# A change to a kernel

A Trainium2 kernel in raw Bass. Each change is traced through the code before it is run; then its result is given, and at the end why.

## The inputs

From the reference program:

~~~python
D_MODEL = 1024
BATCH = 1
SEQ = 256
DEPTH = 2
GRID_W = 64
CTX_LEN = 256
EPS = 1e-6
NEG_INF = -1e30
D_A = 1024
K_A = 3
N_HEADS = 8
N_KV = 2
HEAD_DIM = 128
GROUP = N_HEADS // N_KV
Q_W = N_HEADS * HEAD_DIM
KV_W = N_KV * HEAD_DIM
WINDOW = 128
BLOCK = 128
ROPE_THETA = 10000.0
D_C = 1024
K_C = 4
LRU_BLOCKS = 8
LRU_BS = D_C // LRU_BLOCKS
LRU_C = 8.0
D_D = 1024
K_D = 31
N_BRANCH = 4
D_FF = -(-8 * D_MODEL // (3 * 256)) * 256
SPLIT_SIZES = (D_A, D_A, D_A, Q_W, KV_W, KV_W, D_C, D_C, D_D, D_D, N_BRANCH * D_MODEL)
N_IN = 3 * D_A + Q_W + 2 * KV_W + 2 * D_C + 2 * D_D + N_BRANCH * D_MODEL
kernel_name = 'hybrid_parallel_dit_block'
_drawn_inputs = setup_inputs
def setup_inputs(seed: int = 0) -> dict:
    key = jax.random.key(seed)
    ks = iter(jax.random.split(key, 40))
    f32 = jnp.float32
    def nrm(shape, scale):
        return jax.random.normal(next(ks), shape, f32) * scale
    u = jax.random.uniform(next(ks), (DEPTH, 2, D_C), f32, 0.9, 0.999)
    s = u ** (1.0 / LRU_C)
    lam = jnp.log(s) - jnp.log1p(-s)
    return {
        'x': nrm((BATCH, SEQ, D_MODEL), 1.0),
        'c': nrm((BATCH, D_MODEL), 1.0),
        'ctx': nrm((BATCH, CTX_LEN, D_MODEL), 1.0),
        'c_ctx': nrm((D_MODEL,), 1.0),
        'w_mod': nrm((DEPTH, D_MODEL, 6 * D_MODEL), 0.5 * D_MODEL ** -0.5),
        'b_mod': nrm((DEPTH, 6 * D_MODEL), 0.02),
        'g_mix': 1.0 + nrm((DEPTH, D_MODEL), 0.02),
        'w_in': nrm((DEPTH, D_MODEL, N_IN), D_MODEL ** -0.5),
        'conv_a': nrm((DEPTH, K_A, D_A), K_A ** -0.5),
        'sink': nrm((DEPTH, N_HEADS), 0.5),
        'conv_c': nrm((DEPTH, K_C, D_C), K_C ** -0.5),
        'conv_c_b': nrm((DEPTH, D_C), 0.02),
        'lru_wa': nrm((DEPTH, 2, LRU_BLOCKS, LRU_BS, LRU_BS), LRU_BS ** -0.5),
        'lru_ba': nrm((DEPTH, 2, D_C), 0.02),
        'lru_wx': nrm((DEPTH, 2, LRU_BLOCKS, LRU_BS, LRU_BS), LRU_BS ** -0.5),
        'lru_bx': nrm((DEPTH, 2, D_C), 0.02),
        'lru_lam': lam,
        'conv_d': nrm((DEPTH, K_D, D_D), K_D ** -0.5),
        'conv_d_b': nrm((DEPTH, D_D), 0.02),
        'ln_d_g': 1.0 + nrm((DEPTH, D_D), 0.02),
        'ln_d_b': nrm((DEPTH, D_D), 0.02),
        'w_a_out': nrm((DEPTH, D_A, D_MODEL), D_A ** -0.5),
        'w_b_out': nrm((DEPTH, Q_W, D_MODEL), Q_W ** -0.5),
        'w_c_out': nrm((DEPTH, D_C, D_MODEL), D_C ** -0.5),
        'w_d_out': nrm((DEPTH, D_D, D_MODEL), D_D ** -0.5),
        'w_out': nrm((DEPTH, D_MODEL, D_MODEL), D_MODEL ** -0.5),
        'g_ffn': 1.0 + nrm((DEPTH, D_MODEL), 0.02),
        'w_ffn_in': nrm((DEPTH, D_MODEL, 2 * D_FF), D_MODEL ** -0.5),
        'w_ffn_out': nrm((DEPTH, D_FF, D_MODEL), D_FF ** -0.5),
        'g_final': 1.0 + nrm((D_MODEL,), 0.02),
    }
def setup_inputs(seed=0):
    import zlib
    import numpy as np
    out = dict(_drawn_inputs(seed))
    spreads = {}
    factors = {'g_mix': 3.714,
     'sink': 8.0,
     'lru_ba': 48.656,
     'lru_bx': 37.798,
     'conv_d_b': 38.489,
     'ln_d_g': 64.0,
     'ln_d_b': 64.0,
     'g_ffn': 7.502,
     'g_final': 8.419,
     'conv_c_b': 3.563}
    for name, (base, spread) in spreads.items():
        noise = np.random.default_rng([zlib.crc32(name.encode()), seed]).standard_normal(out[name].shape)
        drawn = base * np.exp(spread * noise) if base else spread * noise
        out[name] = jnp.asarray(drawn.astype(out[name].dtype))
    for name, factor in factors.items():
        out[name] = (out[name] * factor).astype(out[name].dtype)
    return out
~~~

## The kernel

This version passes the check below. Parts that the changes do not touch are left out, as marked.

~~~python
from contextlib import ExitStack
import numpy as np
import concourse.bass as bass
from concourse import mybir
P = 128
F32 = mybir.dt.float32
F32R = mybir.dt.float32r
ALU = mybir.AluOpType
ACT = mybir.ActivationFunctionType
AX = mybir.AxisListType
ds = bass.ds
DEPTH = 2
# ... lines 13 to 20 left out
TAPS_A, TAPS_C, TAPS_D = 3, 4, 31
# ... lines 22 to 53 left out
for _name, _n in (("b_mod", 48), ("g_mix", 8), ("g_ffn", 8), ("conv_a", 24), ("conv_c", 32), ("conv_c_b", 8),
# ... lines 55 to 74 left out
    def __init__(self, sem, names, base=0):
        self.sem = sem
        self.names = names.split()
        self.base = base
    def at(self, n, name):
        return n * len(self.names) + (self.base + self.names.index(name) + 1)
def build(nc, stream, modw, lruw, xT, cT, prm, rope, consts, outT):
    with ExitStack() as ctx:
# ... lines 83 to 91 left out
        S = sb("S", KC * NT)
        G = sb("G", KC * GW)
# ... lines 94 to 102 left out
        MOD = sb("MOD", 2 * 48)
        AMP = sb("AMP", 2 * 2 * KC)
        CIN = sb("CIN", 2 * KC)
        SILC = sb("SILC", 32 * KC)
        SG = sb("SG", 2 * KC)
        LC = sb("LC", 2 * 16)
        LT = sb("LT", 5 * 16)
        EPST = sb("EPST", 2)
        WARM = sb("WARM", 1)
        BD2 = sb("BD2", KC)
        SM = sb("SM", 3 * 14)
        PS = ctx.enter_context(nc.psum_tensor("PS", [P, 8, 512], F32))
        HB = LT[:, 32:64]
        EPSC, EPS4 = EPST[:, 0:1], EPST[:, 1:2]
        IDENT, ONES, ROT = CST[:, 0:P], CST[:, P:2 * P], CST[:, 2 * P:3 * P]
        TRI = [CST[:, 3 * P:4 * P], CST[:, 4 * P:5 * P]]
        SEL = CST[:, 5 * P:5 * P + 2]
        COS, SIN = ROPE[:, 0:NX], ROPE[:, NX:2 * NX]
        def tmp(i, a=0, b=NT):
            return TMP[:, i * NT + a:i * NT + b]
        KT = [tmp(0), tmp(1)]
        VT = [[S[:, (4 + c // 2) * NT + (c % 2) * 256 + kv * P:(4 + c // 2) * NT + (c % 2) * 256 + kv * P + P]
               for c in range(4)] for kv in range(KVH)]
        PR = [tmp(4), PADA[:, 0:NT]]
        PT = [tmp(5), PADA[:, NT:2 * NT]]
        QS = [[S[:, (2 + s) * NT + q * P:(2 + s) * NT + q * P + P] for q in range(4)] for s in range(2)]
        MROW = [tmp(6, 0, NX), tmp(6, NX, NT)]
        ALT = [CD[:, 0:NT], tmp(2), CD[:, NT:2 * NT], tmp(3), tmp(5), tmp(6), PADA[:, 0:NT], PADA[:, NT:2 * NT]]
        KR = [CD[:, 4 * NT:5 * NT], CD[:, 5 * NT:6 * NT]]
        QR = [[S[:, (6 + t) * NT + s * NX:(6 + t) * NT + s * NX + NX] for t in range(2)] for s in range(2)]
        def lru(n, j, w=NT):
            if n == KC - 1 and j in (0, 2):
                return row(CD, KC - 2 + j // 2, w)
            return (ALT[j] if n % 2 else S[:, j * NT:(j + 1) * NT])[:, 0:w]
        def ctx_first(ap):
            return ap.rearrange("p (c t) -> p c t", c=2)[:, ::-1]
        def par(l, name, i=0, n=1):
            return PRM[:, ds(i + (l * NPRM + _cols[name]), n)] if not isinstance(i, int) else \
                PRM[:, l * NPRM + _cols[name] + i:l * NPRM + _cols[name] + i + n]
        def row(t, j, w=NT, a=0):
            return t[:, j * NT + a:j * NT + a + w] if isinstance(j, int) else t[:, ds(j * NT + a, w)]
        def lc(j, n, d):
            return LC[:, ds(n + (16 * j + 8 * d), 1)]
        def hb(n):
            return HB[:, n:n + 1]
        def bank(b, w=NT, a=0):
            return PS[:, b, a:a + w]
        def seqs(ap, c):
            return ap.rearrange("p (c t) -> p c t", c=c)
        def padded(j, c, shift=0):
            base = G[:, j * GW:j * GW + GW] if isinstance(j, int) else G[:, ds(j * GW, GW)]
            return base.rearrange("p (c t) -> p c t", c=2)[:, 0:c, PAD + shift:PAD + shift + NX]
        MOD_HOMES = [S[:, 0:SLAB], S[:, SLAB:2 * SLAB], RAW[:, SLAB:2 * SLAB], TMP[:, 2 * NT:6 * NT],
                     G[:, 0:SLAB], G[:, SLAB:2 * SLAB], CD[:, 0:SLAB], CD[:, SLAB:2 * SLAB]]
        MOD_ORDER = [j + h * (MOD_FIRST // 2) for j in range(MOD_FIRST // 2) for h in range(2)]
        SQUARES = [PADA[:, 0:NT], PADA[:, NT:2 * NT]]
        raw_loaded = [sem(f"raw_loaded{s}") for s in range(2)]
        hi_done = [sem(f"hi_done{s}") for s in range(2)]
        lo_done = [sem(f"lo_done{s}") for s in range(2)]
        tile_done = [sem(f"tile_done{s}") for s in range(2)]
        slab_out = [sem(f"slab_out{s}") for s in range(2)]
        mod_loaded = [sem(f"mod_loaded{s}") for s in range(2)]
        mod_used = [sem(f"mod_used{s}") for s in range(2)]
        mod_copied = [sem(f"mod_copied{s}") for s in range(2)]
        mod_cols = sem("mod_cols")
        in_loaded, par_loaded, lru_loaded = sem("in_loaded"), sem("par_loaded"), sem("lru_loaded")
        x_loaded, rope_loaded = [sem(f"x_loaded{j}") for j in range(2)], sem("rope_loaded")
        first_loaded = [sem(f"first_loaded{j}") for j in range(MOD_FIRST // 2)]
        table_set = sem("table_set")
        out_stored = sem("out_stored")
        eps_set, sigmoid_c, silu_c = sem("eps_set"), sem("sigmoid_c"), sem("silu_c")
        def stage_sems(l):
            a = {}
            def st(name, names=""):
                a[name] = Steps(sem(f"{name}_{l}"), names)
            def both(name, names, turns):
                a[name] = Steps(sem(name), names) if l == 0 else Steps(L[0][name].sem, names, turns * len(names.split()))
            st("lam_a", "abs exp")
            st("lam_v", "pos den inv z z2 p6 p5 p4 p3 p2 p1 p0 log sp c0 c1 hb")
            first = " ".join(f"m0_{p} m1_{p} a0_{p} a1_{p}" for p in range(KC // 2)) + " pad" if l == 0 else "m0 m1 a0 a1"
            st("mod_v", f"b2 {first} m2 m3 m4 m5 a2 a3")
# ... lines 184 to 191 stand in the diff
            st("ci_r", "b0 b1 h0 h1 rec y")
            st("ci_h", "zh")
            st("ci_l", "zl")
            st("ci_p", "gates")
            st("ac_a", "c" if l else "c zh")
            st("ac_v", "c0 c1 c2" if l else "g c0 c1 c2")
            st("cd")
            both("bz_h", "z", KC)
            both("bz_l", "z", KC)
            st("ab_a", "z0 z1")
            st("ab_v", "p0 l0 l1" if l else "e0 e1 p0 p1 l0")
            for nm in ("co", "ao", "do"):
                both(f"{nm}_a", "sg", KC)
            st("bo_a", "sg")
            both("ao_v", "t", KC)
            both("do_v", "t", KC)
            st("bo_v", "s")
            st("kv_a", "c0 v0 x0 x1")
            st("kv_v", "a0 a1 b0 s0 b1 s1")
            st("kv_p", "r0 r1")
            st("q_a", "c0 c1 x0 x1" if l == 0 else "c0 c1")
            st("q_v", "a0 b0 s0 b1 s1")
            st("q_p", "r0 r1")
            ctx_unit = l == 0
            st("di_qs")
            st("di_a", "p0 e0 p1 e1 t0 " + ("p2a p2 e2 " if ctx_unit else "") + "t1 " + ("t2 " if ctx_unit else "") + "zh th")
            st("di_v", "k0 m0 s0 n0 f0 k1 m1 s1 n1 f1 " + ("m2 s2 n2 f2 " if ctx_unit else "") + "d0 r0 q0 d1 r1 q1 "
               + ("d2 r2 q2a q2 " if ctx_unit else ""))
            st("di_s", " ".join(f"s{u}" for u in range(2 + ctx_unit)))
            st("di_p", " ".join(x for x, _ in ATTENTION[l] if x[0] in "to"))
            tiles = range(KC)
            st("ln_v", " ".join(["mu"] + [f"c{k}" for k in tiles] + ["rstd", "n0"]
                                + [f"n{k} s{k - 1}" for k in tiles if k > 0] + [f"s{KC - 1}"]))
            st("ln_a", " ".join([f"q{k}" for k in tiles] + ["rms"] + [f"g{k}" for k in tiles]))
            st("ln_p", "mean var")
            st("ln_h")
            st("ln_l")
            st("pad_v")
            st("ws_a")
            st("ws_v")
            for nm in ("wo", "fo"):
                st(f"{nm}_v", "x0")
            for f in range(len(FF_PARTS)):
                both(f"fi{f}_a", "sg zh", FF_PARTS[f])
                both(f"fi{f}_v", "p z", FF_PARTS[f])
            return a
        L = []
        for l in range(DEPTH):
            L.append(stage_sems(l))
        fin_a, fin_p, fin_v, fin_s = sem("fin_a"), sem("fin_p"), sem("fin_v"), sem("fin_s")
        block = ctx.enter_context(nc.Block())
        def all_out(e, l, stage):
            for s in range(2):
                e.wait_ge(slab_out[s], pair_base(l, stage) + 1)
        def read(e, l, stage):
            for s in range(2):
                e.wait_ge(tile_done[s], 2 * pair_base(l, stage))
        def out_of(e, l, stage, n):
            e.wait_ge(slab_out[n % 2], pair_base(l, stage) + n // 2 + 2)
        def residual_of(name):
            return "wo" if name == "w_out" else "fo"
        def seqs_of(l):
            return 2 if l == 0 else 1
        @block.sync
        def _(sp):
            def load(n, s):
                sp.dma_start(RAW[:, s * SLAB:(s + 1) * SLAB], slab_of(stream, n)).then_inc(raw_loaded[s], 16)
            def load_mod(n, s):
                sp.dma_start(CD[:, s * SLAB:(s + 1) * SLAB], slab_of(modw, n)).then_inc(mod_loaded[s], 16)
            def slab_of(t, n):
                return t[n] if isinstance(n, int) else t[ds(n, 1)]
            sp.dma_start(CIN[:, :], cT).then_inc(in_loaded, 16)
            sp.dma_start(CST[:, :], consts).then_inc(par_loaded, 16)
            sp.dma_start(PRM[:, :], prm).then_inc(par_loaded, 16)
            for j in range(2):
                part = slice(j * KC // 2 * NT, (j + 1) * KC // 2 * NT)
                sp.dma_start(X[:, part], xT[:, part]).then_inc(x_loaded[j], 16)
            load(0, 0)
            for j, n in enumerate(MOD_ORDER):
# ... lines 271 to 333 left out
        def _(pe):
# ... lines 335 to 426 left out
            def stage_and_sums(l, name, nk, before, after, nm, w, wo):
                b = pair_base(l, name)
                for n in range(4):
# ... lines 430 to 432 left out
                    slab(i + b, s, [(Z, wo), (Z, wo)], nk, before if n == 0 else None, slots,
                         halves=1 if in_order(l, name, i == 0) else 2,
                         columns_free=(L[l]["mod_v"].sem, L[l]["mod_v"].at(0, "m3")) if mods and n == 0 else None)
# ... lines 436 to 455 left out
            for p in range(MOD_FIRST // 2):
# ... lines 457 to 459 left out
                if p > 0:
                    pe.wait_ge(L[0]["mod_v"].sem, L[0]["mod_v"].at(0, f"m1_{p - 1}"))
# ... lines 462 to 468 left out
            for l in range(DEPTH):
                a = L[l]
                W = seqs_of(l) * NX
                if l > 0:
                    pe.wait_ge(a["mod_v"].sem, a["mod_v"].at(0, "m5"))
# ... lines 474 to 476 left out
                def gates(n):
                    pe.wait_ge(a["cf_v"].sem, a["cf_v"].at(n, "u3"))
# ... lines 479 to 482 left out
                    last.then_inc(a["ci_p"].sem, 1)
# ... lines 484 to 595 left out
                for k in range(KC):
                    last = mm(seqs(bank(5, W), seqs_of(l)), ONES, padded(k, seqs_of(l)), k == 0, k == KC - 1)
# ... lines 598 to 609 left out
                pe.wait_ge(a["mod_v"].sem, a["mod_v"].at(0, "m5"))
# ... lines 611 to 618 left out
        def _(act):
            def fn(out, in_, f, **kw):
                return nc.scalar.activation(out, in_, f, **kw)
# ... lines 622 to 637 left out
            def stage(l, name, body, some=None, rows_first=False):
# ... lines 639 to 654 left out
                lo, hi = some or (0, pairs - last)
                hi -= rows_first
                for start, end in [(lo, skip), (skip, hi)] if skip > lo else [(lo, hi)]:
                    with act.Fori(start, end) as i:
                        for s in range(2):
                            one(i, s, start=start)
                if rows_first:
                    for s in range(2):
                        one(hi, s, start=hi, high_first=s == 0)
                if last:
                    for s in range(2):
                        one(pairs - 1, s, more=False)
            def norm_squares(l, nm, w, tiles_):
                for k in tiles_:
                    fn(row(S, k, w) if k else bank(7, w), row(X, k, w), ACT.Square)\
                        .then_inc(L[l][nm + "_a"].sem if l < DEPTH else fin_a, 1)
            def stage_and_squares(l, name, after, nm, w):
                b, end = pair_base(l, name), (l, name) == (DEPTH - 1, STAGES[-1][0])
                mods, use, skip = MOD_IN.get((l, name), (0, 0, 0))
                table(ACT.Sqrt)
                for n in range(4):
                    i, s = n // 2, n % 2
                    for slot in range(mods):
                        mod_rows(slot, 2 * i + use + s)
                    if n < (2 if end else 3):
                        tiles(i + b, s)
                        high(i + b + 1, s)
                    first = L[l][residual_of(name) + "_v"]
                    act.wait_ge(first.sem, first.at(n, "x0"))
                    norm_squares(after, nm, w, range(2 * n, 2 * n + 1))
                    out_of(act, l, name, n)
                    norm_squares(after, nm, w, range(2 * n + 1, 2 * n + 2))
            def norm_root(l, nm, c_all):
                na, np_ = L[l][nm + "_a"].sem, L[l][nm + "_p"].sem
                act.wait_ge(np_, 1)
                fn(tmp(0, 0, c_all * NX), bank(7, c_all * NX), ACT.Sqrt, scale=1.0 / D, bias=EPSC).then_inc(na, 1)
            def norm_high(l, nm, shift, c_all, some=None):
                na, nv = L[l][nm + "_a"].sem, L[l][nm + "_v"].sem
                for k in some or range(KC):
                    for c in range(c_all):
                        act.wait_ge(nv, 1 + k * c_all + c + 1)
                        fn(row(HH, k, NX, c * NX), row(S, k, NX, c * NX) if some else bank(2 + 2 * (k % 2) + c, NX), ACT.Identity,
                           bias=MOD[:, c * 48 + shift + k:c * 48 + shift + k + 1]).then_inc(na, 1)
            def decay(l):
                if l > 0:
                    act.wait_ge(L[l - 1]["lam_v"].sem, len(L[l - 1]["lam_v"].names))
                ls = L[l]["lam_a"].sem
                fn(LT[:, 0:16], par(l, "lam", 0, 16), ACT.Abs).then_inc(ls, 1)
                act.wait_ge(ls, 1)
                fn(LT[:, 16:32], LT[:, 0:16], ACT.Exp, scale=-1.0).then_inc(ls, 1)
            act.wait_ge(in_loaded, 16)
            fn(SG[:, :], CIN[:, :], ACT.Sigmoid).then_inc(sigmoid_c, 1)
            act.wait_ge(par_loaded, 32)
            decay(0)
            for k in range(KC):
                act.wait_ge(x_loaded[k // (KC // 2)], 16)
                if k > 2:
                    act.wait_ge(L[0]["n1_s"].sem, k - 2)
                fn(SQUARES[k % 2] if k else tmp(1), row(X, k), ACT.Square).then_inc(L[0]["n1_a"].sem, 1)
            act.wait_ge(eps_set, 3)
            table(ACT.Sqrt)
            high(0, 0)
            norm_root(0, "n1", 2)
            for p in range(MOD_FIRST // 2):
                for s in range(2):
                    mod_rows(s, p)
                norm_high(0, "n1", 0, 2, range(2 * p, 2 * p + 2))
            for l in range(DEPTH):
                a = L[l]
                C = seqs_of(l)
                W = C * NX
                if l > 0:
                    norm_root(l, "n1", 2)
                    high(pair_base(l, "c_in"), 1)
                    norm_high(l, "n1", 0, 2)
                else:
                    high(0, 1)
                av, aa = a["ci_v"], a["ci_a"]
                ks = a["kv_a"]
                b = pair_base(l, "c_in")
                fa, fv = a["cf_a"], a["cf_v"]
                def front(n):
# ... lines 737 to 742 stand in the diff
                def roots(n):
                    for d in range(2):
                        act.wait_ge(aa.sem, aa.at(n, f"a{d}"))
                        fn(lru(n, 2 * d), lru(n, 4 + d), ACT.Sqrt).then_inc(a["ci_s"].sem, 1)
                def gelu(n):
                    s = n % 2
                    act.wait_ge(fv.sem, fv.at(n, "p"))
                    fn(seqs(tmp(4, 0, W), C), padded(n, C), ACT.Tanh, scale=GELU_C * GELU_A).then_inc(fa.sem, 1)
                def decays(n):
                    act.wait_ge(a["ci_p"].sem, n + 1)
                    if n > 1:
                        act.wait_ge(a["ci_l"].sem, n - 1)
                    for j, name in enumerate(("r", "i")):
                        for d in range(2):
                            out = lru(n, 2 * d + j)
                            fn(seqs(out, 2) if d else ctx_first(out), seqs(bank(4 + 2 * d + j), 2), ACT.Tanh, scale=0.5,
                               bias=hb(n + 16 * j + 8 * d)).then_inc(aa.sem, 1)
                    for d in range(2):
                        act.wait_ge(aa.sem, aa.at(n, f"r{d}"))
                        fn(lru(n, 4 + d), lru(n, 2 * d), ACT.Tanh, scale=lc(1, n, d), bias=lc(1, n, d)).then_inc(aa.sem, 1)
                    for d in range(2):
                        fn(lru(n, 6 + d), lru(n, 2 * d), ACT.Exp, scale=lc(0, n, d), bias=lc(0, n, d)).then_inc(aa.sem, 1)
                def z_high(n):
                    act.wait_ge(a["ci_r"].sem, a["ci_r"].at(n, "y"))
                    fn(row(ZH, n, W), lru(n, 5, W), ACT.Copy).then_inc(a["ci_h"].sem, 1)
                for n in range(KC):
                    s, m = n % 2, b + n // 2
                    front(n)
                    if n > 1:
                        roots(n - 2)
                    high(m + 1, s)
                    gelu(n)
                    if n > 0:
                        decays(n - 1)
                    if n > 1:
                        z_high(n - 2)
                b = pair_base(l, "kv")
                tiles(b, 0)
                for t in range(2):
                    fn(KR[t], bank(t), ACT.Copy).then_inc(*((slab_out[0], 1) if t else (ks.sem, 1)))
                act.wait_ge(slab_out[1], b + 1)
                high(b + 1, 0)
                roots(KC - 2)
                decays(KC - 1)
                z_high(KC - 2)
                act.wait_ge(a["ci_l"].sem, KC - 1)
                tiles(b, 1)
                for t in range(2):
                    fn(row(S, 4 + t), bank(2 + t), ACT.Copy).then_inc(*((slab_out[1], 1) if t else (ks.sem, 1)))
                high(b + 1, 1)
                roots(KC - 1)
                act.wait_ge(av.sem, av.at(KC - 1, "iu1"))
                act.wait_ge(ks.sem, ks.at(0, "c0"))
                out_of(act, l, "kv", 0)
                for t in range(2):
                    fn(KT[t][:, NX:NT], KR[t][:, NX:NT], ACT.Copy).then_inc(ks.sem, 1)
                def gate(which, at=0):
                    def body(n, s, m):
                        fn(tmp(at + s, 0, W), bank(2 * s, W), ACT.Sigmoid).then_inc(a[which + "_a"].sem, 1)
                    return body
                def q_in(n, s, m):
                    qs = a["q_a"].sem
                    for t in range(2):
                        fn(QR[s][t], bank(2 * s + t, NX), ACT.Copy).then_inc(qs, 1)
                    if l == 0:
                        for t in range(2):
                            fn(row(CD, 2 * n + t, NC, NX), bank(2 * s + t, NC, NX), ACT.Copy).then_inc(qs, 1)
                b = pair_base(l, "q")
                act.wait_ge(a["kv_p"].sem, 2)
                act.wait_ge(a["kv_v"].sem, a["kv_v"].at(0, "a1"))
                dv, da, dp = a["di_v"], a["di_a"], a["di_p"]
                units = 3 if l == 0 else 2
                def stage_q(n, s):
                    fn(row(S, 2 + s, W), row(CD, n, W), ACT.Copy).then_inc(a["di_qs"].sem, 1)
                for n in range(4):
                    tiles(b + n // 2, n % 2)
                    q_in(n, n % 2, b + n // 2)
                    if n < 3:
                        high(b + n // 2 + 1, n % 2)
# ... lines 822 to 827 left out
                def probs(n, u):
                    sm = 14 * u
                    act.wait_ge(dv.sem, dv.at(n, f"n{u}"))
                    if u < 2:
                        fn(PR[u], bank(4 + u), ACT.Exp, scale=SCALE, bias=SM[:, sm + 4:sm + 5],
                           accum_out=SM[:, sm + 6:sm + 7]).then_inc(da.sem, 1)
                    else:
                        for q in range(2):
                            fn(PR[0][:, q * NC:(q + 1) * NC], bank(6, NC, q * NC), ACT.Exp, scale=SCALE,
                               bias=SM[:, sm + 4 + q:sm + 5 + q], accum_out=SM[:, sm + 6 + q:sm + 7 + q]).then_inc(da.sem, 1)
# ... lines 838 to 843 left out
                def d_in(n, s, m, more=True):
# ... lines 845 to 867 left out
                    fn(padded(n, C), seqs(bank(2 * s + 1, W), C), ACT.Tanh, scale=0.5).then_inc(da.sem, 1)
# ... lines 869 to 875 left out
                stage(l, "c_out", gate("co"), some=(0, 3))
# ... lines 877 to 905 left out
                stage(l, "a_out", gate("ao"), some=(0, 1))
                for k in range(KC):
                    act.wait_ge(lv.sem, lv.at(0, f"c{k}"))
                    fn(padded(k, C), seqs(row(CD, k, W), C), ACT.Square).then_inc(la.sem, 1)
                table(ACT.Sigmoid)
                stage(l, "a_out", gate("ao"), some=(1, 2))
                act.wait_ge(lp.sem, lp.at(0, "var"))
                fn(tmp(5, 0, W), bank(5, W), ACT.Sqrt, scale=1.0 / D, bias=EPS4).then_inc(la.sem, 1)
                for k in range(KC):
                    act.wait_ge(lv.sem, max(lv.at(0, f"n{k}"), lv.at(0, f"s{k - 2}") if k > 1 else 0))
                    fn(bank(5 + k % 2, W), row(CD, k, W), ACT.Sigmoid, bias=par(l, "ln_b", k)).then_inc(la.sem, 1)
                table(ACT.Sigmoid)
                stage(l, "a_out", gate("ao"), some=(2, 3))
# ... lines 919 to 929 left out
                stage(l, "d_out", gate("do"), some=(0, 3))
# ... lines 931 to 955 left out
                for f in range(len(FF_PARTS)):
                    fa, fv = a[f"fi{f}_a"], a[f"fi{f}_v"]
                    def ff_in(n, s, m):
                        fn(tmp(s, 0, W), bank(2 * s, W), ACT.Sigmoid).then_inc(fa.sem, 1)
                        act.wait_ge(fv.sem, fv.at(n, "z"))
                        fn(row(ZH, n, W), bank(7, W), ACT.Copy).then_inc(fa.sem, 1)
# ... lines 962 to 969 left out
            fn(tmp(0, 0, NX), bank(7, NX), ACT.Sqrt, scale=1.0 / D, bias=EPSC).then_inc(fin_a, 1)
        @block.vector
        def _(dve):
# ... lines 973 to 980 left out
            def stage(l, name, body, some=None):
# ... lines 982 to 988 left out
                with dve.Fori(*(some or (0, pairs - last))) as i:
# ... lines 990 to 1000 left out
            def decay_rates(l):
# ... lines 1002 to 1004 left out
                ts(pos, par(l, "lam", 0, 16), -1.0, 0.0, MUL, MAX).then_inc(lv.sem, 1)
# ... lines 1006 to 1024 left out
                ts(HB, par(l, "ba", 0, 32), 0.5, None, MUL).then_inc(lv.sem, 1)
# ... lines 1026 to 1034 left out
            for l in range(DEPTH):
# ... lines 1036 to 1038 left out
                mv = a["mod_v"]
                def modulation(lo, hi, cols, names, which, g, off):
                    dve.wait_ge(mod_cols, cols)
                    for c in range(2):
                        tt(MOD[:, c * 48 + lo:c * 48 + hi], PS[:, 4, 0:96].rearrange("p (n c) -> p c n", c=2)[:, c, lo:hi],
                           par(l, "b_mod", lo, hi - lo), ADD).then_inc(mv.sem, 1)
                    dve.wait_ge(mv.sem, mv.at(0, names[0]))
                    for c in range(2 if names[1] else 0):
                        stt(AMP[:, (2 * which + c) * KC:(2 * which + c + 1) * KC],
                            MOD[:, c * 48 + off:c * 48 + off + KC], 1.0, par(l, g, 0, KC), ADD, MUL).then_inc(mv.sem, 1)
                    if names[1]:
                        dve.wait_ge(mv.sem, mv.at(0, names[1]))
                ts(BD2[:, :], par(l, "conv_d_b", 0, KC), 2.0, None, MUL).then_inc(mv.sem, 1)
# ... lines 1052 to 1056 left out
                if l == 0:
# ... lines 1058 to 1064 left out
                        tt(tmp(1), tmp(1), SQUARES[k % 2], ADD).then_inc(sums, 1)
                    rows = G[:, :].rearrange("p (k n) -> p k n", n=GW)
                    V.memset(rows[:, KC - 1:KC, PAD + NX:PAD + NX + 2 * PAD], 0.0).then_inc(slab_out[0], 1)
                    V.memset(rows[:, KC - 1:KC, GW - PAD:GW], 0.0).then_inc(slab_out[1], 1)
                    inverse_root("n1", 2, tmp(1))
                    nv, na, nh = a["n1_v"].sem, a["n1_a"].sem, a["n1_h"].sem
                    for p in range(KC // 2):
                        dve.wait_ge(mod_cols, 2 * p + 2)
                        for c in range(2):
                            tt(MOD[:, c * 48:c * 48 + 16].rearrange("p (h n) -> p h n", h=2)[:, :, 2 * p:2 * p + 2],
                               PS[:, 4, 0:32].rearrange("p (h n c) -> p c h n", h=2, c=2)[:, c, :, 2 * p:2 * p + 2],
                               par(l, "b_mod", 0, 16).rearrange("p (h n) -> p h n", h=2)[:, :, 2 * p:2 * p + 2], ADD).then_inc(mv.sem, 1)
                        dve.wait_ge(mv.sem, mv.at(0, f"m1_{p}"))
                        for c in range(2):
                            stt(AMP[:, c * KC + 2 * p:c * KC + 2 * p + 2], MOD[:, c * 48 + 8 + 2 * p:c * 48 + 10 + 2 * p], 1.0,
                                par(l, "g_mix", 2 * p, 2), ADD, MUL).then_inc(mv.sem, 1)
                        dve.wait_ge(mv.sem, mv.at(0, f"a1_{p}"))
                        for k in range(2 * p, 2 * p + 2):
                            for c in range(2):
                                stt(row(S, k, NX, c * NX), row(X, k, NX, c * NX), AMP[:, c * KC + k:c * KC + k + 1],
                                    tmp(1, c * NX, (c + 1) * NX), MUL, MUL).then_inc(nv, 1)
                        for k in range(2 * p, 2 * p + 2):
                            for c in range(2):
                                dve.wait_ge(na, KC + 1 + 2 * k + c + 1)
                                stt(row(HL, k, NX, c * NX), row(S, k, NX, c * NX), MOD[:, c * 48 + k:c * 48 + k + 1],
                                    row(HH, k, NX, c * NX).bitcast(F32), ADD, SUB).then_inc(nh, 1)
                    V.memset(rows[:, :, 0:PAD], 0.0)
                    V.memset(rows[:, 0:KC - 1, PAD + NX:PAD + NX + 2 * PAD], 0.0)
                    V.memset(rows[:, 0:KC - 1, GW - PAD:GW], 0.0).then_inc(mv.sem, 1)
                    dve.wait_ge(mv.sem, mv.at(0, "pad"))
                    decay_rates(0)
                else:
                    modulation(0, 16, (l + 1) * NMOD, ("m1", "a1"), 0, "g_mix", 8)
                if l > 0:
                    modulation(16, 32, (l + 1) * NMOD, ("m3", None), 1, "g_ffn", 32)
                    modulation(32, 48, (l + 1) * NMOD, ("m5", "a3"), 1, "g_ffn", 32)
                def norm(nm, which, shift, c_all):
                    na, nv, nh = a[nm + "_a"].sem, a[nm + "_v"].sem, a[nm + "_h"].sem
                    def scaled(k):
                        for c in range(c_all):
                            if k > 1:
                                dve.wait_ge(nh, (k - 2) * c_all + c + 1)
                            stt(bank(2 + 2 * (k % 2) + c, NX), row(X, k, NX, c * NX),
                                AMP[:, (2 * which + c) * KC + k:(2 * which + c) * KC + k + 1],
                                bank(7, NX, c * NX), MUL, MUL).then_inc(nv, 1)
                    def lows(k):
                        for c in range(c_all):
                            dve.wait_ge(na, KC + 1 + k * c_all + c + 1)
                            stt(row(HL, k, NX, c * NX), bank(2 + 2 * (k % 2) + c, NX),
                                MOD[:, c * 48 + shift + k:c * 48 + shift + k + 1],
                                row(HH, k, NX, c * NX).bitcast(F32), ADD, SUB).then_inc(nh, 1)
                    scaled(0)
                    for k in range(KC):
                        if k + 1 < KC:
                            scaled(k + 1)
                        lows(k)
                if l > 0:
                    inverse_root("n1", 2)
                    norm("n1", 0, 0, 2)
                def conv(out, src_at, n, c, name, taps, step, first_bias=None, some=None):
                    o = seqs(out, c)
                    for k in some or range(taps):
                        src, w = src_at(k - taps // 2), par(l, name, n + 8 * k)
                        if k == 0 and first_bias is not None:
                            ins = ts(o, src, w, first_bias, MUL, ADD)
                        elif k == 0:
                            ins = ts(o, src, w, None, MUL)
                        else:
                            ins = stt(o, src, w, o, MUL, ADD)
                        step(k, ins)
                av, aa = a["ci_v"], a["ci_a"]
                fa, fv = a["cf_a"], a["cf_v"]
                ar = a["ci_r"]
                def lows(n):
                    s, m = n % 2, b + n // 2
                    for h in range(2):
                        dve.wait_ge(hi_done[s], 2 * m + (h + 1))
                        x = slice(s * SLAB + h * HALF, s * SLAB + (h + 1) * HALF)
# ... lines 1143 to 1158 stand in the diff
                    s = n % 2
                    dve.wait_ge(fa.sem, fa.at(n, "th"))
                    stt(padded(n, C), seqs(tmp(4, 0, W), C), 1.0, seqs(bank(2 * s + 1, W), C), ADD, MUL).then_inc(slab_out[s], 1)
                def weights(n):
                    for d in range(2):
                        dve.wait_ge(aa.sem, aa.at(n, f"i{d}"))
                        u, i = tmp(n % 2), lru(n, 2 * d + 1)
                        stt(seqs(i, 2), seqs(i, 2), 1.0, seqs(u, 2) if d else ctx_first(u), ADD, MUL).then_inc(av.sem, 1)
                def sums(n):
                    for d in range(2):
                        dve.wait_ge(aa.sem, aa.at(n, f"a{d}"))
                        dve.wait_ge(av.sem, av.at(n, f"iu{d}"))
                        x = lru(n, 2 * d + 1)
                        stt(x, lru(n, 6 + d), 1.0, x, ADD, MUL).then_inc(av.sem, 1)
                def driven(n, d):
                    return bank(4 + d) if n == KC - 1 else lru(n, 2 * d + 1)
                def scans(n):
                    for d in range(2):
                        dve.wait_ge(a["ci_s"].sem, a["ci_s"].at(n, f"s{d}"))
                        dve.wait_ge(av.sem, av.at(n, f"w{d}"))
                        tt(driven(n, d), lru(n, 2 * d + 1), lru(n, 2 * d), MUL).then_inc(ar.sem, 1)
                    for d in range(2):
                        dve.wait_ge(ar.sem, ar.at(n, f"b{d}"))
                        h, x, c = lru(n, 4 + d), driven(n, d), lru(n, 6 + d)
                        if d:
                            h, x, c = h[:, ::-1], x[:, ::-1], c[:, ::-1]
                        V.tensor_tensor_scan(h, c, x, 0.0, MUL, ADD).then_inc(ar.sem, 1)
                def outputs(n):
                    dve.wait_ge(ar.sem, ar.at(n, "h1"))
                    tt(seqs(lru(n, 0, W), C), ctx_first(lru(n, 4))[:, 0:C], seqs(lru(n, 5, W), C), ADD).then_inc(ar.sem, 1)
                    dve.wait_ge(ar.sem, ar.at(n, "rec"))
                    dve.wait_ge(slab_out[n % 2], b + n // 2 + 2)
                    stt(seqs(lru(n, 5, W), C), seqs(lru(n, 0, W), C), 0.25, padded(n, C), MUL, MUL).then_inc(ar.sem, 1)
                def z_out(n):
                    dve.wait_ge(a["ci_h"].sem, n + 1)
                    z_low(n, W, lru(n, 5, W)).then_inc(a["ci_l"].sem, 1)
                b = pair_base(l, "c_in")
                for n in range(KC):
                    front(n)
                    if n > 1:
                        scans(n - 2)
                    gelu(n)
                    if n > 1:
                        outputs(n - 2)
                    if n > 0:
                        weights(n - 1)
                    lows(n + 2)
                    if n > 0:
                        sums(n - 1)
                z_out(KC - 3)
                scans(KC - 2)
                outputs(KC - 2)
                weights(KC - 1)
                sums(KC - 1)
                z_out(KC - 2)
                def gated(which, first=False, at=0):
                    def body(n, s, m):
                        sa = a[which + "_a"]
                        dve.wait_ge(sa.sem, sa.at(n, "sg"))
                        if first:
                            tt(row(S, n, W), tmp(at + s, 0, W), bank(2 * s + 1, W), MUL).then_inc(slab_out[s], 1)
                        else:
                            sv = a[which + "_v"]
                            dve.wait_ge(slab_out[1 - s], m + (1 + s))
                            tt(bank(7, W), tmp(s, 0, W), bank(2 * s + 1, W), MUL).then_inc(sv.sem, 1)
                            dve.wait_ge(sv.sem, sv.at(n, "t"))
                            tt(row(S, n, W), row(S, n, W), bank(7, W), ADD).then_inc(slab_out[s], 1)
                    return body
                def cosines(sa, sv, n, s, out):
                    for t in range(2):
                        dve.wait_ge(sa.sem, sa.at(n, f"x{t}" if "x0" in sa.names else f"c{t}"))
                        tt(out(t), bank(2 * s + t, NX), COS, MUL).then_inc(*((slab_out[s], 1) if t else (sv.sem, 1)))
                def turned(sv, sp_, n, s, out):
                    dve.wait_ge(sp_.sem, sp_.at(n, "r1"))
                    for t in range(2):
                        turn = bank(6 + s, NX, t * NX)
                        tt(turn, turn, SIN, MUL).then_inc(sv.sem, 1)
                        dve.wait_ge(sv.sem, sv.at(n, f"b{t}"))
                        tt(out(t), out(t), turn, ADD).then_inc(sv.sem, 1)
# ... lines 1238 to 1240 left out
                dve.wait_ge(av.sem, av.at(KC - 1, "iu1"))
# ... lines 1242 to 1251 left out
                for n in range(3):
                    dve.wait_ge(tile_done[n % 2], 2 * (pair_base(l, "q") + n // 2) + 2)
                    cosines(a["q_a"], a["q_v"], n, n % 2, lambda t: query(n, t))
                    if n == 0:
                        scans(KC - 1)
                        outputs(KC - 1)
                        z_out(KC - 1)
# ... lines 1259 to 1265 left out
                def maxima(n, u):
                    sink = par(l, "sink", n)
# ... lines 1268 to 1276 left out
                    else:
                        step(V.reduce_max(mx, seqs(bank(6), 2), AX.X), "m2")
# ... lines 1279 to 1287 left out
                def d_in_slab(n, s, m):
# ... lines 1289 to 1306 left out
                    dve.wait_ge(da.sem, da.at(n, "th"))
                    stt(padded(n, C), padded(n, C), 1.0, seqs(bank(2 * s, W), C), ADD, MUL).then_inc(slab_out[s], 1)
# ... lines 1309 to 1311 left out
                def conv_d(taps):
                    sv = a["cd"].sem
                    for i, k in taps:
                        for t in range(2):
                            j = 2 * i + t
                            acc = seqs(bank(4 + i % 2, W, t * W) if l else bank(4 + 2 * (i % 2) + t, W), C)
                            w = par(l, "conv_d", j + 8 * k)
                            out = seqs(row(CD, j, W), C) if k == TAPS_D - 1 else acc
                            if k > 0:
                                dve.wait_ge(sv, 2 * conv_order().index((i, k - 1)) + t + 1)
                            if k == 0:
                                ins = ts(out, padded(j, C, -(TAPS_D // 2)), w, BD2[:, j:j + 1], MUL, ADD)
                            else:
                                ins = stt(out, padded(j, C, k - TAPS_D // 2), w, acc, MUL, ADD)
# ... lines 1326 to 1355 left out
                for n in range(KC):
# ... lines 1357 to 1362 left out
                    tt(seq[:, 0:C, PAD:PAD + NX], seqs(tmp(s, 0, W), C), seqs(bank(2 * s + 1, W), C), MUL)\
                        .then_inc(*((slab_out[s], 1) if l else (sv.sem, 1)))
                    conv_d(taps[1:2])
                    for k in range(TAPS_A):
# ... lines 1367 to 1370 left out
                        o = acc = seqs(bank(6 + s, W) if l else tmp(2 + s, 0, W), C)
                        if l and k == TAPS_A - 1:
                            o = seqs(row(S, n, W, NX), C)
                        src, w = seq[:, 0:C, PAD + k - TAPS_A // 2:PAD + k - TAPS_A // 2 + NX], par(l, "conv_a", n + 8 * k)
# ... lines 1375 to 1408 left out
                stage(l, "a_out", gated("ao"), some=(0, 1))
# ... lines 1410 to 1414 left out
                stage(l, "a_out", gated("ao"), some=(1, 2))
# ... lines 1416 to 1418 left out
                def ln_gate(k):
                    dve.wait_ge(la.sem, la.at(0, f"g{k}"))
                    stt(row(CD, k, W), row(CD, k, W), par(l, "ln_b", k), bank(5 + k % 2, W), ADD, MUL)\
                        .then_inc(lv.sem, 1)
                for k in range(KC):
                    stt(row(CD, k, W), row(CD, k, W), par(l, "ln_g", k), bank(4, W), MUL, MUL).then_inc(lv.sem, 1)
# ... lines 1425 to 1427 left out
                stage(l, "a_out", gated("ao"), some=(2, 3))
# ... lines 1429 to 1436 left out
                stage(l, "d_out", gated("do"), some=(0, 3))
# ... lines 1438 to 1464 left out
                def added_and_summed(name, gt, after, nm):
                    b, last = pair_base(l, name), (l, name) == (DEPTH - 1, STAGES[-1][0])
                    half = a[residual_of(name) + "_v"].sem
                    sq, part = (L[after][nm + "_a"].sem, L[after][nm + "_s"].sem) if after < DEPTH else (fin_a, fin_s)
                    for n in range(KC // 2):
                        s, m = n % 2, b + n // 2
                        for k in range(max(1, 2 * n - 2), 2 * n):
                            dve.wait_ge(sq, k + 1)
# ... lines 1473 to 1486 left out
                for f in range(len(FF_PARTS)):
                    fa, fv = a[f"fi{f}_a"], a[f"fi{f}_v"]
                    def ff_in(n, s, m):
                        dve.wait_ge(fa.sem, fa.at(n, "sg"))
# ... lines 1491 to 1494 left out
                        dve.wait_ge(fa.sem, fa.at(n, "zh"))
# ... lines 1496 to 1509 left out
            for k in range(KC):
                stt(CD[:, k * NX:(k + 1) * NX], row(X, k, NX), par(0, "g_final", k), tmp(1, 0, NX), MUL, MUL)\
# ... lines 1512 to 1520 left out
    at = dict(zip(("a_b", "a_c", "a_u", "q", "k", "v", "r_g", "r_u", "d_v", "d_g", "gl"),
                  np.cumsum([0, D, D, D, D, 256, 256, D, D, D, D])))
# ... lines 1523 to 1571 left out
def kernel(**inputs):
# ... lines 1573 to 1576 left out
    for l in range(DEPTH):
# ... lines 1578 to 1582 left out
        prm.append(np.concatenate(
            [columns(w[k][l]) for k in ("b_mod", "g_mix", "g_ffn", "conv_a", "conv_c", "conv_c_b", "lru_ba", "lru_bx",
# ... lines 1585 to 1600 left out
~~~

## The check

Each version is built for the chip and then run in the instruction-level simulator with its race detector on. The run must end, and the outputs must be finite and agree with the reference within bounds. A version can fail by a data race, a semaphore race, a deadlock, NaN or inf, wrong values, a read of memory that it has not written, or a refusal by the build. The simulator fills memory that was never written with NaN and refuses most reads of bytes that still belong to an earlier tile.

## Change 1, to the kernel above

~~~diff
--- before.py
+++ after.py
@@ -184,8 +184,8 @@
             for nm in ("n1", "n2"):
                 for eng in "apvhs":
                     st(f"{nm}_{eng}")
-            st("cf_a", "ru sq th")
-            st("cf_v", "u0 u1 u2 u3 p")
+            st("cf_a", "ru u0 sq th")
+            st("cf_v", "u1 u2 u3 p")
             st("ci_a", "r0 r1 i0 i1 t0 t1 a0 a1")
             st("ci_s", "s0 s1")
             st("ci_v", "iu0 iu1 w0 w1")
@@ -737,6 +737,12 @@
                     s, m = n % 2, b + n // 2
                     act.wait_ge(tile_done[s], 2 * m + 1)
                     fn(padded(n, 2), seqs(bank(2 * s), 2), ACT.Copy).then_inc(fa.sem, 1)
+                    act.wait_ge(fa.sem, fa.at(n, "ru"))
+                    if n > 1:
+                        act.wait_ge(a["ci_p"].sem, n - 1)
+                        act.wait_ge(av.sem, av.at(n - 2, "iu1"))
+                    fn(seqs(tmp(s), 2), padded(n, 2, -(TAPS_C // 2)), ACT.Identity, scale=par(l, "conv_c", n),
+                       bias=par(l, "conv_c_b", n)).then_inc(fa.sem, 1)
                     tiles(m, s)
                     act.wait_ge(slab_out[1 - s], m + (1 + s))
                     fn(tmp(4, 0, W), bank(2 * s + 1, W), ACT.Square).then_inc(fa.sem, 1)
@@ -1143,16 +1149,13 @@
                         tt(WL[:, x], RAW[:, x], WH[:, x].bitcast(F32), SUB).then_inc(lo_done[s], 1)
                 def front(n):
                     s = n % 2
-                    if n > 1:
-                        dve.wait_ge(a["ci_p"].sem, n - 1)
-                        dve.wait_ge(av.sem, av.at(n - 2, "iu1"))
-                    dve.wait_ge(fa.sem, fa.at(n, "ru"))
+                    if n > 2:
+                        z_out(n - 3)
+                    dve.wait_ge(fa.sem, fa.at(n, "u0"))
                     def tap(k, ins):
                         ins.then_inc(fv.sem, 1)
-                        if k == 0 and n > 2:
-                            z_out(n - 3)
                         dve.wait_ge(fv.sem, fv.at(n, f"u{k}"))
-                    conv(tmp(s), lambda d: padded(n, 2, d), n, 2, "conv_c", TAPS_C, tap, first_bias=par(l, "conv_c_b", n))
+                    conv(tmp(s), lambda d: padded(n, 2, d), n, 2, "conv_c", TAPS_C, tap, some=range(1, TAPS_C))
                     dve.wait_ge(fa.sem, fa.at(n, "sq"))
                     stt(padded(n, C), seqs(tmp(4, 0, W), C), 1.0 / GELU_A, seqs(bank(2 * s + 1, W), C), ADD, MUL).then_inc(fv.sem, 1)
                 def gelu(n):
~~~

### Trace

1. Hunks in order.
   - `cf_a` becomes "ru u0 sq th" and `cf_v` becomes "u1 u2 u3 p", so one step name moves from the Vector semaphore to the Scalar one.
   - Scalar `front(n)` gains a wait on its own "ru". For n > 1 it also gains waits on `ci_p` and on `iu1`. It then gains an Identity activation that reads `padded(n, 2, -2)` in G and writes `tmp(s)`.
   - Vector `front(n)` loses the two n > 1 waits, swaps "ru" for "u0", calls `z_out(n - 3)` first, and runs conv_c only for k = 1, 2, 3.

2. Do the semaphore counts still match? Per n, Scalar increments `cf_a` for the Copy (ru), the Identity (u0), the Square (sq) and the Tanh in `gelu` (th): four increments, four names. Vector increments `cf_v` for taps 1, 2, 3 and then for p: four and four. For n = 0 the values are ru=1, u0=2, sq=3, th=4 and u1=1, u2=2, u3=3, p=4. For n = 7 they are 29..32 on both. PE's `gates` waits on "u3" by name, and each layer has its own semaphore. In `tap`, k runs 1..3 and `f"u{k}"` is a valid name each time. The counts agree.

3. Is the value the same? The removed step was `ts(o, src, w, first_bias, MUL, ADD)` with src = `padded(n, 2, 0 - 2)` and w = `par(l, "conv_c", n + 0)`. Identity computes scale*in + bias with the same operands. Taps 1..3 take the `stt(o, src, w, o, ...)` branch, because k is never 0. `some=range(1, 4)` is truthy. The arithmetic is preserved.

4. Is the new instruction legal? `scale` and `bias` are [P,1] SBUF pointers. The kernel already passes both as pointers in `decays`, through `lc(1, n, d)`. Input and output are both SBUF, with shapes [P, 2, NX] each. The Trainium skill's ScalarE page gives the affine with per-partition pointer operands and says cheap functions such as identity sit in every table set. No build refusal is visible here.

5. `tmp(s)` as a written buffer, n > 1: can Scalar overwrite u of n-2 too early? Its readers are PE's gate matmuls, covered by `ci_p >= n - 1`, and Vector's `weights(n-2)`, covered by `av.at(n - 2, "iu1")`. Both waits moved to Scalar ahead of the write. For n = 2 they ask for `ci_p` 1 and `iu1` of 0. The reuse is ordered.

6. `tmp(s)` for n = 0 and 1: earlier users of TMP rows 0 and 1 are the norm. In layer 0 Vector reads `tmp(1)` in each scaling `stt`, and Scalar's `norm_high` waits for every one of those `n1_v` counts before the loop. `tmp(0)` is the root that feeds the inverse, which precedes those same increments. In layer 1 `norm_high` waits on `n1_v` likewise, after all the older FFN reads in Vector's queue. Ordered.

7. Do the moved waits make a cycle? Scalar trip n waits for `weights(n-2)`, which is in Vector trip n-1. That trip needs sq and th of n-1, the roots of n-3 and the i values of n-2, all issued in Scalar trip n-1. `z_out(n-3)` at the head of Vector trip n needs `z_high(n-3)`, at the tail of Scalar trip n-1. That in turn needs `outputs(n-3)` in Vector trip n-1, ahead of `weights(n-2)`. At n = 3: Vector trip 2 runs `outputs(0)`, Scalar trip 2 ends with `z_high(0)`, Vector trip 3 starts with `z_out(0)`. The last trip, n = 7, has the same shape. No cycle appears.

8. Reads of G's interior: the Copy writes it, and the added `act.wait_ge(fa.sem, fa.at(n, "ru"))` orders the Identity behind it. Later the p `stt` overwrites `padded(n, C)` on Vector, which has waited for u0 by then. Closed by those two waits.

9. Reads of G's pads are a different matter. `padded(n, 2, -2)` starts at column PAD-2 of each sequence, so the Identity reads two pad columns per sequence. Who writes them? In layer 0 Vector does, for rows 0 to `KC - 2` with `V.memset(rows[:, :, 0:PAD], 0.0)` and `V.memset(rows[:, 0:KC - 1, PAD + NX:PAD + NX + 2 * PAD], 0.0)`. The second sequence's left pad falls in the latter range. Only the third memset increments, as `mod_v` "pad", and the printed wait on that name is `dve.wait_ge(mv.sem, mv.at(0, "pad"))`, on Vector alone.
   Before the change all four pad-reading taps ran on Vector behind that wait. Scalar's Copy and Tanh touch the interior only.

10. Does some other chain order Scalar's u0 of n = 0 behind the memsets? Its waits are `tile_done[0] >= 2*m + 1` and "ru". `tile_done` comes from PE, which needs the HH and HL tiles. HL's last `n1_h` increment is on Vector **before** the three memsets. HH comes from Scalar's `norm_high`, which waits for `n1_v`, earlier still. The weight lows of slab 0 could give an order only if Vector made them after the memsets. Yet the printed Vector code from "pad" to `front(0)` computes none: `lows(n + 2)` starts at slab 2, after `front(0)`. PE's entry waits before the first slab are partly left out, so a wait on "pad" there cannot be excluded, but no printed line shows one.

11. By n = 1 the gap closes: `gelu(0)` on Scalar waits for `fv` p of 0, which Vector issues after its "pad" wait. So the exposed access is u0 of n = 0 in layer 0, reading G row 0 pads while Vector may still be at its memsets. Before those memsets the bytes belong to the modulation slabs homed in `G[:, 0:SLAB]`. Physical time probably favours the memset, since matmuls on PE and Scalar's Copy intervene, so the value may come out right; that delay is not a synchronisation.

12. Layer 1: Scalar's n1 waits follow Vector's queue through the previous layer. Any pad rewriting there lies in lines left out, so nothing is concluded.

13. Ranking: counts, values, operands, `tmp(s)` reuse and progress all close. The first fault expected is the unordered pair in layer 0: Vector's pad memsets of G row 0 against Scalar's tap 0 read, with the "pad" semaphore waited on only by Vector. The race detector should report a data race. The remaining doubt is a hidden PE wait that would carry the order.

Verdict before the run: it fails with a data race (chance of passing: 24 in 100).

### Result

The version failed with a data race.

~~~text
RaceCondition: Single-core race (core 0)
READ(G) without proper synchronization with prior op WRITE(G) which is DVE instruction #64, but this READ is only synchronized with DVE instructions through #63.
Prior Instruction I-13881 : DVE Memset out=[dt.float32@G_set:[[4576, 128], [572, 8], [1, 15]]] mode=Const constant=0 
Current Instruction I-11037 : ACT Activation wait:S[cf_a_0]>=1 out=[dt.float32@TMP_set:[[3584, 128], [1, 512]]] in=[dt.float32@G_set+13:[[4576, 128], [286, 2], [1, 256]], dt.float32@PRM_set+120:[[928, 128], [1, 1]], dt.float32@PRM_set+88:[[928, 128], [1, 1]], 0] func=ActivationFunctionType.Identity  update:S[cf_a_0]++1
~~~

## Why change 1 failed

Another version passed the same check. Against the failing version:

~~~diff
--- before.py
+++ after.py
@@ -738,6 +738,8 @@
                     act.wait_ge(tile_done[s], 2 * m + 1)
                     fn(padded(n, 2), seqs(bank(2 * s), 2), ACT.Copy).then_inc(fa.sem, 1)
                     act.wait_ge(fa.sem, fa.at(n, "ru"))
+                    if l == 0 and n == 0:
+                        act.wait_ge(a["mod_v"].sem, a["mod_v"].at(0, "pad"))
                     if n > 1:
                         act.wait_ge(a["ci_p"].sem, n - 1)
                         act.wait_ge(av.sem, av.at(n - 2, "iu1"))
~~~

The message pairs a Vector Memset on G with the new Scalar Identity. The Memset's `[572, 8], [1, 15]` is `V.memset(rows[:, :, 0:PAD], 0.0)`, so PAD is 15. The read starts at offset 13, which is 15 - 2 from `padded(n, 2, -(TAPS_C // 2))`, and takes pad columns 13 and 14. Its second sequence starts at 286 + 13 = 299 and takes 299 and 300, which lie in the second memset's range, 271 to 300.

The rule, from the message: a read must be synchronized with the write before it. Scalar was synchronized only through Vector instruction #63, and the memset is #64. Its printed waits, `tile_done` and "ru", lead back to Vector work issued before the memsets, likely the last `n1_h` increments.

In the passing kernel tap 0 ran on Vector behind `dve.wait_ge(mv.sem, mv.at(0, "pad"))`. Moving it to Scalar left that wait behind.

The repair adds the same wait on Scalar for `l == 0 and n == 0`. That is a real order, since the third memset's increment follows the other two on a queue that the Trainium skill's PSUM page calls strict FIFO. Its overview page calls unsynced concurrent access a real hazard, so a chip could read stale pads; wrong values there are not run.

The trace in hindsight. Steps 9 and 10 decided it: the pads are written on Vector, and no printed Scalar wait ahead of the first tap 0 read follows those writes. One count in step 9 is false: "all four pad-reading taps". The shifts are -2, -1, 0 and 1, and shift 0 reads only the interior, so three taps read pads. Step 10's doubt about an unseen PE wait on "pad" is settled: the message shows synchronization only through #63. The pass supports steps 2 to 8, and step 12's open question about layer 1 raised no report, with the added wait confined to layer 0. Step 11's remark that the value "may come out right" is a guess about timing and not run.

To carry over. When one tap of a convolution moves to another engine, list the writers of its halo columns as well as of its interior, and check that the new engine waits on the pad memsets' semaphore, or has a chain of waits that leads back to the completed memsets, before its first read.
